# A change to a kernel

A Trainium2 kernel in raw Bass. Each change is traced through the code before it is run; then its result is given, and at the end why.

## The inputs

From the reference program:

~~~python
D_MODEL = 1024
BATCH = 1
SEQ = 256
DEPTH = 1
CTX_LEN = 256
GRID_W = 64
A_HEADS = 4
A_DK = 128
A_DV = 128
A_KW = A_HEADS * A_DK
A_VW = A_HEADS * A_DV
A_CHUNK = 64
B_GROUPS = 4
B_GW = 128
B_W = B_GROUPS * B_GW
B_CHUNK = 2 * GRID_W
D_FF = -(-8 * D_MODEL // (3 * 256)) * 256
N_MOD = 6
EPS = 1e-6
CTX_STATE_COLS = 2 * A_KW + A_VW
SPLIT_IDX = (A_KW, 2 * A_KW, 2 * A_KW + A_VW, 3 * A_KW + A_VW, 3 * A_KW + 2 * A_VW,
             3 * A_KW + 2 * A_VW + B_W, 3 * A_KW + 2 * A_VW + 2 * B_W,
             3 * A_KW + 2 * A_VW + 2 * B_W + D_MODEL)
IN_COLS = 3 * A_KW + 2 * A_VW + 2 * B_W + 2 * D_MODEL
DEPTH_2 = 2
N_MIXERS = 2
N_SB_LAYERS = (DEPTH_2 + 1) // 2
N_MLA_LAYERS = DEPTH_2 // 2
Q_BLOCK = 128
SB_HEADS = 16
SB_HEAD_DIM = D_MODEL // SB_HEADS
MLA_HEADS = 16
MLA_Q_LORA = 256
MLA_KV_LORA = 128
MLA_NOPE_DIM = 64
MLA_ROPE_DIM = 32
MLA_V_DIM = 64
ROPE_THETA = 10000.0
D_FF_2 = 2816
FFN_RESIDUAL_WEIGHT = 0.5
N_NORMS_PER_LAYER = 6
def setup_inputs(seed=0):
    out = dict(first_inputs(seed))
    for name, value in second_inputs(seed + 1).items():
        if name != "x":
            out[name + "_2"] = value
    return out
def setup_inputs(seed=0):
    import zlib
    import numpy as np
    out = dict(_drawn_inputs(seed))
    spreads = {}
    factors = {'ctx': 4.762,
     'c_ctx': 6.229,
     'b_mod': 3.159,
     'g_norm_a': 2.827,
     'ln_v_g': 5.714,
     'ln_v_b': 36.357,
     'b_s': 3.184,
     'mla_q_norm_2': 3.235}
    for name, (base, spread) in spreads.items():
        noise = np.random.default_rng([zlib.crc32(name.encode()), seed]).standard_normal(out[name].shape)
        drawn = base * np.exp(spread * noise) if base else spread * noise
        out[name] = __import__('jax').numpy.asarray(drawn.astype(out[name].dtype))
    for name, factor in factors.items():
        out[name] = (out[name] * factor).astype(out[name].dtype)
    return out
~~~

## The kernel

This version passes the check below. Parts that the changes do not touch are left out, as marked.

~~~python
from contextlib import ExitStack
import concourse.bass as bass
from concourse import mybir
F32 = mybir.dt.float32
F32R = mybir.dt.float32r
I32 = mybir.dt.int32
ALU = mybir.AluOpType
ACT = mybir.ActivationFunctionType
AX = mybir.AxisListType.X
P = 128
T = 256
D = 1024
KD = D // P
# ... lines 14 to 19 left out
C_ID, C_ONE, C_TRI, C_NEG, C_INV, C_SGN, C_SEL, C_END = 0, 128, 256, 384, 640, 641, 642, 644
S_CC, S_BMOD, S_GMIX, S_GFFN, S_GFIN, S_GNA, S_LBG, S_NG2, S_QN, S_KVN, S_END = (
    0, 16, 64, 72, 80, 88, 89, 105, 201, 203, 204)
class Lane:
    def __init__(self, eng, sem):
        self.eng, self.sem, self.n, self.met = eng, sem, 0, {}
    def wait(self, *marks):
        for m in marks:
            if not m:
                continue
            if isinstance(m, list):
                self.wait(*m)
                continue
            sem, value = m
            if self.met.get(id(sem), 0) < value:
                self.met[id(sem)] = value
                self.eng.wait_ge(sem, value)
    def do(self, fn, *marks):
        self.wait(*marks)
        self.n += 1
        fn(self.eng).then_inc(self.sem, 1)
        return self.mark
    def quiet(self, fn, *marks):
        self.wait(*marks)
        fn(self.eng)
# ... lines 45 to 49 left out
        self.t, self.busy = t, []
# ... lines 51 to 53 left out
    def next(self):
        s = self.slots[self.i % len(self.slots)]
        self.i += 1
        return s
def weight_plan():
    plan = [("win", i, 2048, True) for i in range(10)]
# ... lines 60 to 67 left out
    plan += [("up", i, 2048, True) for i in range(FT)]
    plan += [("down", i, 1408, True) for i in range(16)]
    for layer in range(2):
        plan += [("up2", 2 * layer * FT + i, 2048, True) for i in range(FT)]
        plan += [("down2", 2 * layer * 16 + i, 1408, True) for i in range(16)]
        if layer == 0:
            plan += [("sbv", i, 2048, True) for i in range(4)]
            plan += [("sbqk", i, 2048, True) for i in range(8)]
# ... lines 76 to 84 stand in the diff
    return plan
def build(nc, a, out, stop=None):
    plan = weight_plan()
    ctx = ExitStack()
    with ctx:
# ... lines 90 to 92 left out
        def fixed(name, cols, dt=F32, shape=None):
# ... lines 94 to 96 left out
        def sem(name):
            return ctx.enter_context(nc.semaphore(name))
        CST = fixed("CST", C_END)
        SM = fixed("SM", S_END)
        X = fixed("X", KD * T, shape=[P, KD, T])
# ... lines 102 to 106 left out
        MOD = fixed("MOD", 96, shape=[P, 48, 2])
        VEC = fixed("VEC", 64)
# ... lines 109 to 113 left out
        RB = Turn([Slot(fixed(f"RB{i}", T)) for i in range(2)])
        SQ = Turn([Slot(fixed(f"SQ{i}", T)) for i in range(3)])
        ACC = Turn([Slot(fixed(f"ACC{i}", T)) for i in range(2)])
        ss_at = (base[0] + 31) // 32 * 32
        TA = Turn([Slot(fixed(f"TA{i}", T)) for i in range(2)])
        TB = Turn([Slot(fixed(f"TB{i}", T)) for i in range(2)])
        TC = Turn([Slot(fixed(f"TC{i}", T)) for i in range(2)])
        mr_at = (base[0] + 31) // 32 * 32
        COS = fixed("COS", T)
# ... lines 123 to 126 left out
        def ph(name, kb, shape, dt=F32):
            return at(name, shape, PB + int(kb * KB), dt)
        BANKS = Turn([Slot(ctx.enter_context(nc.psum_tensor(f"PS{i}", [P, 512], F32))) for i in range(8)])
        PE = Lane(nc.tensor, sem("s_pe"))
        AC = Lane(nc.scalar, sem("s_act"))
        DV = Lane(nc.vector, sem("s_dve"))
        PO = Lane(nc.gpsimd, sem("s_pool"))
# ... lines 134 to 140 left out
        def load_small(dst, src):
            ins[0] += 16
            AC.quiet(lambda e, d=dst, r=src: e.dma_start(d, r).then_inc(s_in, 16))
            return (s_in, ins[0])
        IDN = CST[:, C_ID:C_ID + 128]
        ONE = CST[:, C_ONE:C_ONE + 128]
# ... lines 147 to 152 left out
        for j, (_, _, _, sp) in enumerate(plan):
# ... lines 154 to 158 left out
        def pump(splits=True):
            moved = True
            while moved:
                moved = False
                j = state["load"]
                if j < len(plan) and (j < NRAW or (j - NRAW) in raw_free):
                    src, i, cols, _ = plan[j]
                    r = j % NRAW
                    SP.quiet(lambda e, r=r, c=cols, s=a[src][i]:
                             e.dma_start(RAW[r][:, 0:c], s).then_inc(s_raw[r], 16),
                             raw_free.get(j - NRAW))
                    loaded[j] = (s_raw[r], 16 * (j // NRAW + 1))
                    state["load"] += 1
                    moved = True
                s = state["split"]
                if splits and s < nsplit:
                    j = at_split[s]
                    if j in loaded and (s < NSPLIT or (s - NSPLIT) in consumed):
                        free = consumed.get(s - NSPLIT)
                        c = plan[j][2]
                        r, h = RAW[j % NRAW], s % NSPLIT
                        for x0, x1 in ((0, c // 2), (c // 2, c)):
                            hi = AC.do(lambda e: e.activation(WH[h][:, x0:x1], r[:, x0:x1], ACT.Copy),
                                       loaded[j], free)
                            lo = DV.do(lambda e: e.tensor_tensor(
                                WL[h][:, x0:x1], r[:, x0:x1], WH[h][:, x0:x1].bitcast(F32), ALU.subtract),
                                hi, free)
                        halves[j] = (WH[h], WL[h], [hi, lo])
                        raw_free[j] = [hi, lo]
                        state["split"] += 1
                        moved = True
        def take(kind):
            j = state["use"]
            assert plan[j][0] == kind, (plan[j], kind)
            state["use"] += 1
            pump()
            if plan[j][3]:
                return j, *halves[j]
            return j, RAW[j % NRAW], None, [loaded[j]]
        def done(j):
            if plan[j][3]:
                consumed[sidx[j]] = PE.mark
            else:
                raw_free[j] = PE.mark
        def mm3(out_, lh, ll, rh, rl, first, last, signal, marks=()):
            PE.wait(*marks)
            PE.quiet(lambda e: e.matmul(out_, lh, rh, start=first, stop=False))
            PE.quiet(lambda e: e.matmul(out_, lh, rl, start=False, stop=False))
            f = lambda e: e.matmul(out_, ll, rh, start=False, stop=last)
            if signal:
                return PE.do(f)
            PE.quiet(f)
            return None
        def project(w, wl, cols, kt, xh, xl, out_, marks):
            for k in range(kt):
                lo, hi_ = cols(k)
                m = mm3(out_, w[:, lo:hi_], wl[:, lo:hi_], xh[:, k, :], xl[:, k, :], k == 0, k == kt - 1,
                        k == kt - 1, marks if k == 0 else ())
            return m
        def pair(kind, xh, xl, ready, kt=KD, marks=()):
            j, w, wl, wm = take(kind)
            b = BANKS.next()
            ms = []
            for t in range(2):
                ms.append(project(w, wl, lambda k, t=t: (k * 256 + t * 128, k * 256 + t * 128 + 128), kt, xh, xl,
                                  b.t[:, t * T:(t + 1) * T], [wm, ready, b.busy]))
            return j, b, [ms[1], ms[1]]
        class ByK:
# ... lines 227 to 230 left out
            def run(self, k, ready):
                xh, xl = self.xh, self.xl
                for (j, w, wl, wm), b in zip(self.got, self.banks):
                    PE.wait(wm, ready, b.busy)
                    for t in range(2):
                        o_ = b.t[:, t * T:(t + 1) * T]
                        if self.tokens:
                            l, ll = (x[:, k, t * P:(t + 1) * P] for x in (xh, xl))
                            rh, rl = (x[:, k * 256:k * 256 + 256] for x in (w, wl))
# ... lines 240 to 243 left out
                        last = k == KD - 1
# ... lines 245 to 253 left out
        def by_k(kinds, xh, xl, ready, tokens=False):
            g = ByK(kinds, xh, xl, tokens)
            for k in range(KD):
                g.run(k, ready[k])
            return g.banks
        def barrier():
            marks = [PE.mark, AC.mark, DV.mark, PO.mark]
            for lane in (PE, AC, DV, PO):
# ... lines 262 to 290 stand in the diff
                               m, rs.busy)
                self.r = DV.do(lambda e: e.reciprocal(rt.t[:, :], rs.t[:, :]), self.m, rt.busy)
                rs.busy = [self.r]
                for t in range(2):
                    self.g = DV.do(lambda e: e.tensor_scalar(dg.t[:, t * P:(t + 1) * P], IDN, rt.t[:, t:t + 1], None,
                                                             ALU.mult), self.r, dg.busy)
                rt.busy = [self.r, self.g]
            def spread(self, copy=True):
                b, dg = self.b, self.dg
                m = PE.do(lambda e: e.matmul(b.t[:, 0:T], ONE, dg.t[:, :], start=True, stop=True), self.g, self.m)
                dg.busy = [m]
                if not copy:
                    return b, m
                rb = RB.next()
                m = AC.do(lambda e: e.activation(rb.t[:, :], b.t[:, 0:T], ACT.Copy), m, rb.busy)
                b.busy = [m]
                return rb, m
            def finish(self, dim):
                self.sums(dim)
                rb, m = self.spread()
                return rb, self.rt, m, self.r
        SP.quiet(lambda e: e.dma_start(SM[:, :], a["small"]).then_inc(s_const, 16))
        SP.quiet(lambda e: e.dma_start(CST[:, :], a["cst"]).then_inc(s_const, 16))
        const = (s_const, 32)
        XC = ph("XC", 80, [P, KD, T])
        FIRST = {}
        for z, i in enumerate((4, 5, 6, 7, 0, 1, 2, 3)):
            t_ = ph(f"MC{i}", 32 + 8 * z if z < 6 else 40 + 8 * z, [P, SLOT])
            if z == 1:
                SP.quiet(lambda e: e.dma_start(X[:, :, :], a["x"]).then_inc(s_x, 16))
# ... lines 321 to 324 left out
        pump(splits=False)
# ... lines 326 to 328 left out
        EPSV = VEC[:, 60:61]
# ... lines 330 to 332 left out
        AC.wait(epsb)
        for lane in (AC, DV, PE):
            lane.wait(const)
# ... lines 336 to 357 left out
        def mods_finish():
            m = None
            while mod_rows:
                i, mr, nr, ready = mod_rows.pop(0)
                b = BANKS.next()
                PE.wait(ready, b.busy)
# ... lines 364 to 374 left out
        def mod_chunk(i, w, wl, wm):
            b = BANKS.next()
            PE.wait(wm, silc, b.busy)
# ... lines 378 to 394 left out
        def mods(n):
            for _ in range(n):
                j, w, wl, wm = take("mod")
                mod_chunk(plan[j][1], w, wl, wm)
                done(j)
                pump()
        HH = ph("HH", 0, [P, KD, T], F32R)
        HL = ph("HL", 8, [P, KD, T], F32R)
# ... lines 403 to 409 left out
        def halves_of(tmp, dh, dl, marks_h=(), marks_l=()):
            h = AC.do(lambda e: e.activation(dh, tmp, ACT.Copy), marks_h)
            low = DV.do(lambda e: e.tensor_tensor(dl, tmp, dh.bitcast(F32), ALU.subtract), h, marks_l)
            return [h, low]
# ... lines 414 to 536 left out
        def plain(dst, kind, col, marks=()):
# ... lines 538 to 577 left out
        def transposed(src, dst, hs, marks, busy=()):
            b = BANKS.next()
            PE.wait(marks, b.busy)
# ... lines 581 to 589 left out
        LG = ph("LG", 16, [P, 4, T])
        PF = ph("PF", 20, [P, 4, T])
# ... lines 592 to 603 left out
        rm = DV.do(lambda e: e.memset(RM[:, :], 1.0), ctx_read)
        rm = DV.do(lambda e: e.memset(RM[:, 0:T:64], 0.0), rm)
        use = {n: [] for n in ("lg", "pf", "dd", "e0", "e1", "qi", "ki", "kd", "kt", "sc", "ss", "av", "hv")}
        def c16(t):
# ... lines 608 to 615 stand in the diff
                       use["lg"])
            k1 = DV.do(lambda e: e.tensor_scalar(F, F, -1.0, 1.0, ALU.mult, ALU.add), a1)
            for h in range(4):
                p1 = DV.do(lambda e: e.tensor_tensor_scan(PF[:, h, :], RM[:, :], LG[:, h, :], 0.0, ALU.mult, ALU.add),
# ... lines 620 to 623 left out
            if dr:
                d2 = DV.do(lambda e: e.tensor_tensor(LG[:, :, :], PF[:, :, :], LG[:, :, :], ALU.subtract), p1)
                B_, bm = LG, d2
            else:
# ... lines 628 to 638 stand in the diff
            use["dd"] = [a6]
            use["lg"] = use["pf"] = [a5, a6, a2, d6]
# ... lines 641 to 647 stand in the diff
            for h in range(4):
                for n in range(4):
                    p0 = 64 * (n % 2)
                    c = h * P + (n // 2) * 64
# ... lines 652 to 668 left out
        def gla_states(dr, u):
            b3 = [BANKS.next() for _ in range(3)]
            PE.wait(u["kt"], [b.busy for b in b3], vm)
# ... lines 672 to 694 left out
        def gla_out(dr, u):
            b2 = [BANKS.next(), BANKS.next()]
            PE.wait(b2[0].busy, b2[1].busy, u["g"], u["d8"], u["pm"])
            for h in range(4):
                for n in range(4):
                    p0, t = 64 * (n % 2), n // 2
                    c = h * P + t * 64
                    z = n if dr == 0 else 3 - n
                    st = S0[:, 4 * dr + h, :] if z == 0 else SS[:, 3 * h + z - 1, :]
                    o_ = b2[n % 2].t[:, c:c + 64]
                    PE.quiet(lambda e: e.matmul(o_, VTX[p0:p0 + 64, t, h * P:(h + 1) * P],
                                                SC[p0:p0 + 64, h, t * 64:t * 64 + 64], start=True, stop=False))
                    f = lambda e: e.matmul(o_, st, QI[:, h, n * 64:n * 64 + 64], start=False, stop=True)
                    m = PE.do(f) if (h == 3 and n == 3) else PE.quiet(f)
            for n in ("sc", "qi", "ss"):
                use[n] = [m]
            for z in range(2):
                v = O[:, :, :].rearrange("p h (t z c) -> p h t z c", t=2, z=2)[:, :, :, z, :]
                s_ = b2[z].t[:, :].rearrange("p (h t c) -> p h t c", h=4, t=2)
                if dr == 0:
                    u["o"] = DV.do(lambda e: e.tensor_copy(v, s_), m)
                else:
                    u["o"] = DV.do(lambda e: e.tensor_tensor(v, v, s_, ALU.add), m, u0["o"])
                b2[z].busy = [u["o"]]
        vb_chunk(0)
        s0m = []
        for dr in range(2):
            b = BANKS.next()
            PE.wait(kcm, b.busy, vm)
            for h in range(4):
                for t in range(2):
                    f = lambda e: e.matmul(b.t[:, h * P:(h + 1) * P], Kc[:, 4 * dr + h, t * P:(t + 1) * P],
                                           VTC[:, t, h * P:(h + 1) * P], start=(t == 0), stop=(t == 1))
                    m = PE.do(f) if (h == 3 and t == 1) else PE.quiet(f)
            s0m.append(DV.do(lambda e: e.tensor_copy(S0[:, 4 * dr:4 * dr + 4, :],
# ... lines 730 to 747 stand in the diff
        mods(2)
        gla_states(1, u1)
        um.append(plain(UU, "win", 2, fc_read))
        mods(1)
        gla_out(1, u1)
        gla_free = [use["lg"], use["dd"], DV.mark]
        gam.append(plain(GA, "win", 0, gla_free))
        om = u1["o"]
        AH = ph("AH", 80, [P, 8, T], F32R)
        AL = ph("AL", 88, [P, 8, T], F32R)
# ... lines 758 to 760 left out
        GU = ph("GU", 48, [P, 4, T])
# ... lines 762 to 772 left out
        PE.wait(m, b.busy)
# ... lines 774 to 779 left out
        b.busy = [m]
# ... lines 781 to 812 left out
        for g in range(4):
            b = BANKS.next()
            PE.wait(d1, row, b.busy)
# ... lines 816 to 819 left out
            ta = TA.next()
            d2 = DV.do(lambda e: e.tensor_tensor(
# ... lines 822 to 824 left out
            d2 = DV.do(lambda e: e.tensor_tensor(GU[:, g, :], GU[:, g, :], ta.t[:, :], ALU.mult), d2, gu)
            ta.busy = [d2]
        gates()
        bh, bl = halves_of(GU[:, :, :], AH[:, 4:8, :], AL[:, 4:8, :], d2)
        gates()
        m3 = AC.do(lambda e: e.activation(GA[:, :, :], GA[:, :, :], ACT.Sigmoid), gam)
        gates()
        mods_finish()
        m3 = AC.do(lambda e: e.activation(GB[:, :, :], GB[:, :, :], ACT.Sigmoid), gbm)
# ... lines 834 to 839 stand in the diff
                for t2 in range(2):
                    b = BANKS.next()
                    for t in range(2):
                        col = (2 * t2 + t) * P
                        m = project(w, wl, lambda k, col=col: (k * 512 + col, k * 512 + col + P), 4,
                                    AH[:, 4 * which:4 * which + 4, :], AL[:, 4 * which:4 * which + 4, :],
                                    b.t[:, t * T:(t + 1) * T], [wm, rd, b.busy])
                    mt = 4 * c + 2 * t2
                    v = b.t[:, :].rearrange("p (a b) -> p a b", a=2)
                    if which == 0:
                        d = DV.do(lambda e, mt=mt, v=v: e.tensor_tensor(MG[:, mt:mt + 2, :], v, GA[:, mt:mt + 2, :],
                                                                        ALU.mult), m, m3)
                        b.busy = [d]
                    else:
                        d = DV.do(lambda e, mt=mt, v=v: e.tensor_tensor(GB[:, mt:mt + 2, :], v, GB[:, mt:mt + 2, :],
                                                                        ALU.mult), m, m3)
# ... lines 856 to 876 stand in the diff
        XH = ph("XH", 0, [P, KD, T], F32R)
        XL = ph("XL", 8, [P, KD, T], F32R)
        GH = ph("GH", 16, [P, FT, T], F32R)
        GL = ph("GL", 38, [P, FT, T], F32R)
        FG = ph("FG", 60, [P, KD, T])
        mf_ = Modulated(X, r2, 40, 24, 0, XH, XL, [vf])
        mf_.run(0, 8)
        hx2 = mf_.ready
        def ffn_up(kind, ready, nn):
            banks = by_k([kind] * 2, XH, XL, ready)
# ... lines 887 to 889 left out
            marks, pend = [], None
            def low_half(c, tc, h):
                low = DV.do(lambda e: e.tensor_tensor(GL[:, c, :], tc.t[:, :], GH[:, c, :].bitcast(F32),
# ... lines 893 to 895 left out
            ms = [None, None]
            for c in range(FT):
                if c < 2:
                    b = banks[c]
                    m = b.done
                    if c == 0:
                        j, b2, m2 = pair(kind, XH, XL, ready[-1])
                        done(j)
                        if nn:
                            rb, rbm = nn.spread()
                elif c == 2:
                    b, m = b2, m2[1]
                else:
                    j, b, ms = pair(kind, XH, XL, ready[-1])
                    done(j)
                    m = ms[1]
                ta, tb, tc = TA.next(), TB.next(), TC.next()
# ... lines 913 to 929 left out
                pend = (c, tc, h)
# ... lines 931 to 934 left out
        def ffn_down(kind, ready, each):
            for mt in range(KD):
                b = BANKS.next()
                for half in range(2):
                    j, w, wl, wm = take(kind)
                    for k in range(11):
                        kk = 11 * half + k
                        m = mm3(b.t[:, 0:T], w[:, k * P:(k + 1) * P], wl[:, k * P:(k + 1) * P], GH[:, kk, :],
                                GL[:, kk, :], kk == 0, kk == 21, k == 10, [wm, ready[kk], b.busy])
                    done(j)
# ... lines 945 to 951 stand in the diff
        def after_first(mt, b, m):
            d = DV.do(lambda e: e.scalar_tensor_tensor(X[:, mt, :], b.t[:, 0:T], MOD[:, 40 + mt, 0:1], X[:, mt, :],
                                                       ALU.mult, ALU.add), m)
            b.busy = [d]
            nf.add(X[:, mt, :], d)
        ffn_down("down", up_ready, after_first)
        def G2(layer, i, k):
            c = S_NG2 + (layer * 6 + i) * 8 + k
            return SM[:, c:c + 1]
# ... lines 961 to 979 stand in the diff
            def each(mt, src, m):
                g = G2H(layer, i, mt) if half else G2(layer, i, mt)
                marks["sq"] = n.add(src, m)
                marks[mt] = AC.do(lambda e: e.activation(FG[:, mt, :], src, ACT.Copy, scale=g), m)
                return [marks[mt], marks["sq"]]
            return n, marks, each
        def residual(n, marks, layer, i):
            n.sums(D)
            rb, rbm = n.spread(copy=False)
            nn = Norm(PO) if layer is not None else None
            last, pend = [], None
            def low_half(k, h):
                low = DV.do(lambda e: e.scalar_tensor_tensor(XL[:, k, :], X[:, k, :], G2(layer, i, k),
                                                             XH[:, k, :].bitcast(F32), ALU.mult, ALU.subtract), h)
                last.append([h, low])
            def scaled(k):
                ta = TA.next()
# ... lines 997 to 1000 left out
            for k in range(KD):
                ta, d0 = nxt
# ... lines 1003 to 1006 left out
                if layer is not None:
# ... lines 1008 to 1011 left out
                    pend = (k, h)
# ... lines 1013 to 1026 left out
        def project_out(kind, AHt, ALt, rd, layer, group):
            AC.quiet(lambda e: e.preload_act_table_set("sqrt_and_others"))
            n, marks, each = collect(layer, 3, False)
            for c in range(4):
                if c < len(group.banks):
                    b = group.banks[c]
                    m = b.done
                else:
                    j, b, ms = pair(kind, AHt, ALt, rd[-1])
                    done(j)
# ... lines 1037 to 1043 stand in the diff
        VT = ph("VT", 16, [P, 2, 1024])
        OH = ph("OH", 24, [P, 8, T], F32R)
        OL = ph("OL", 32, [P, 8, T], F32R)
        QK = Turn([Slot(ph(f"QK{i}", 40 + 2 * i, [P, 2, T])) for i in range(2)])
# ... lines 1048 to 1054 left out
        vts = []
# ... lines 1056 to 1058 left out
        rt, rtm = n2.rt, n2.r
        for c in range(4):
            if c < 2:
                b, m = vb[c], vb[c].done
            else:
                j, w, wl, wm = take("sbv")
# ... lines 1065 to 1068 left out
                if c == 2:
                    rb, rbm = n2.spread()
# ... lines 1071 to 1076 left out
        rt.busy = [v]
        def sb_scores(qk, e_, ready):
# ... lines 1079 to 1081 left out
            PE.wait(ready, b.busy)
# ... lines 1083 to 1106 left out
        def sb_mid(b, sp, g):
            PE.wait(g, nu)
# ... lines 1109 to 1125 left out
        def sb_back(ob, h, aw, g):
            p0 = 64 * (h % 2)
            PE.wait(g, vts, ob.busy if h % 2 == 0 else [])
# ... lines 1129 to 1148 left out
        for pr in range(10):
# ... lines 1150 to 1176 left out
            pump()
        n, marks = project_out("sbo", OH, OL, oready, 0, group)
        n2, xs = residual(n, marks, 0, 4)
        n, marks = ffn2(0, False, xs, n2)
        n2, xs = residual(n, marks, 1, 0)
        rope = rope_tables()
        n, marks = ffn2(1, True, xs, n2)
        n2, xs = residual(n, marks, 1, 2)
# ... lines 1185 to 1191 stand in the diff
        KF = ph("KF", 67, [P, 16, T])
        SW = Turn([Slot(ph(f"SW{i}", 83 + 4 * i, [P, 4, T])) for i in range(2)])
# ... lines 1194 to 1294 stand in the diff
            PE.quiet(lambda e: e.matmul(b.t[:, 0:128], QF[0:96, h, 0:P], KF[0:96, h, 0:P], start=True, stop=False,
                                        skip_group_check=True))
            PE.quiet(lambda e: e.matmul(b.t[:, 128:384], QF[0:96, h, P:T], KF[0:96, h, :], start=False, stop=False,
                                        skip_group_check=True))
            PE.quiet(lambda e: e.matmul(b.t[:, 0:128], IDN, NEGM[:, P:2 * P], start=False, stop=False,
                                        skip_group_check=True))
            m = PE.do(lambda e: e.matmul(b.t[:, 256:384], IDN, NEGM[:, P:2 * P], start=False, stop=True,
                                         skip_group_check=True))
# ... lines 1303 to 1320 left out
        def mla_mid(sx, d):
            b = BANKS.next()
            PE.wait(d, b.busy)
# ... lines 1324 to 1331 left out
        def mla_back(ob, h, pt, c):
            p0 = 64 * (h % 2)
            PE.wait(c, vts, ob.busy if h % 2 == 0 else [])
            v = lambda t: VT1[:, t, h * 64:h * 64 + 64]
            PE.quiet(lambda e: e.matmul(ob.t[p0:p0 + 64, 0:256], v(0), pt.t[:, 0:256], start=True, stop=False,
                                        skip_group_check=True))
            m = PE.do(lambda e: e.matmul(ob.t[p0:p0 + 64, 128:256], v(1), pt.t[:, 256:384], start=False, stop=True,
                                         skip_group_check=True))
            pt.busy = [m]
            return m
        oready = []
        sc, ex, dv, pt_ = {}, {}, {}, {}
# ... lines 1344 to 1353 stand in the diff
                ex[h + 2] = mla_exp(*sc.pop(h + 2))
            if 0 <= h + 1 < 16:
                dv[h + 1] = mla_divide(*ex.pop(h + 1))
            if 0 <= h < 16:
                pt_[h] = mla_mid(*dv.pop(h))
# ... lines 1359 to 1370 left out
        n, marks = project_out("mlao", OH, OL, oready, 1, group)
        n2, xs = residual(n, marks, 1, 4)
        n, marks = ffn2(1, False, xs, n2)
        _, last = residual(n, marks, None, None)
        SP.quiet(lambda e: e.dma_start(out, X[:, :, :]).then_inc(s_out, 16), last)
        SP.wait((s_out, 16))
def kernel(**inputs):
# ... lines 1378 to 1383 left out
    def cols(w, n):
        K, N = w.shape
        return con(w.reshape(K // P, P, N // n, n).transpose(2, 1, 0, 3)).reshape(N // n, P, K // P * n)
# ... lines 1387 to 1405 left out
    cst[:, C_INV] = np.tile(inv, 8)
    cst[:, C_SGN] = np.tile(np.repeat([-1.0, 1.0], 16), 4)
    cst[0:4, C_SEL:C_SEL + 2] = np.tile(np.eye(2), (2, 1))
    cc = np.stack([vec(g["c"][0]), vec(g["c_ctx"])], axis=2).reshape(P, 16)
    small = np.concatenate(
        [cc, vec(g["b_mod"][0]), vec(g["g_mix"][0]), vec(g["g_ffn"][0]), vec(g["g_final"]), vec(g["g_norm_a"][0]),
         vec(g["lb_gamma"].reshape(-1)), vec(g["norm_g_2"].reshape(-1)), vec(g["mla_q_norm_2"][0]),
# ... lines 1413 to 1419 stand in the diff
        "cst": cst,
        "small": small,
        "x": g["x"][0].T.reshape(KD, P, T).transpose(1, 0, 2),
        "ctx": g["ctx"][0].T.reshape(KD, P, T).transpose(1, 0, 2),
        "rows": np.concatenate([g["ln_v_g"], g["ln_v_b"], g["b_s"].reshape(1, 512)], axis=0),
# ... lines 1425 to 1430 left out
        "wo": cols(g["w_o"][0], 256),
        "up": paired(g["w_up"][0]),
        "down": down(g["w_down"][0]),
        "up2": np.concatenate([paired(w) for w in wu2], axis=0),
        "down2": np.concatenate([down(w) for w in wd2], axis=0),
        "sbv": cols(sb[:, 2048:3072], 256),
        "sbqk": paired(sb[:, 0:2048]),
# ... lines 1438 to 1444 stand in the diff
    }
    nc = _bacc.Bacc("TRN2", target_bir_lowering=False, num_devices=1)
    arrays, aps = {}, {}
    for name, v in arr.items():
# ... lines 1449 to 1456 left out
~~~

## The check

Each version is built for the chip and then run in the instruction-level simulator with its race detector on. The run must end, and the outputs must be finite and agree with the reference within bounds. A version can fail by a data race, a semaphore race, a deadlock, NaN or inf, wrong values, a read of memory that it has not written, or a refusal by the build. The simulator fills memory that was never written with NaN and refuses most reads of bytes that still belong to an earlier tile.

## Change 1, to the kernel above

~~~diff
--- before.py
+++ after.py
@@ -76,9 +76,7 @@
             plan += [("sbo", i, 2048, True) for i in range(4)]
         else:
             plan += [("mla0", 0, 2048, True), ("mla1", 0, 2048, True)]
-            plan += [("mla2", 0, 1024, True)]
-            plan += [("mlakv", 0, 2048, True)]
-            plan += [("mlaq", i, 1536, True) for i in range(2)]
+            plan += [("mlaq", 0, 1536, True), ("mlakv", 0, 2048, True), ("mlaq", 1, 1536, True)]
             plan += [("mlao", i, 2048, True) for i in range(4)]
         plan += [("up2", (2 * layer + 1) * FT + i, 2048, True) for i in range(FT)]
         plan += [("down2", (2 * layer + 1) * 16 + i, 1408, True) for i in range(16)]
@@ -262,29 +260,35 @@
                 lane.wait(*marks)
         class Norm:
             def __init__(self, lane=DV):
-                self.acc, self.n, self.last, self.lane = ACC.next(), 0, None, lane
+                self.acc, self.n, self.last, self.lane, self.pend = ACC.next(), 0, None, lane, None
             def add(self, src, marks):
-                q = SQ.next() if self.n else self.acc
-                dst = q.t
-                m = AC.do(lambda e: e.activation(dst[:, 0:T], src, ACT.Square), marks, q.busy)
+                q = self.acc if self.n == 0 else SQ.next()
+                m = AC.do(lambda e: e.activation(q.t[:, 0:T], src, ACT.Square), marks, q.busy)
+                self.gather()
                 if self.n:
-                    acc = self.acc.t
-                    self.last = self.lane.do(lambda e: e.tensor_tensor(acc[:, :], acc[:, :], dst[:, :], ALU.add),
-                                             m, self.last)
-                    q.busy = [self.last]
+                    self.pend = (q, m)
                 else:
                     self.last = m
                 self.n += 1
                 return m
+            def gather(self):
+                if self.pend:
+                    acc, (q, m) = self.acc.t, self.pend
+                    self.last = self.lane.do(lambda e: e.tensor_tensor(acc[:, :], acc[:, :], q.t[:, :], ALU.add),
+                                             m, self.last)
+                    q.busy = [self.last]
+                    self.pend = None
             def sums(self, dim):
                 acc, b = self.acc.t, BANKS.next()
                 self.b = b
-                PE.wait(self.last, b.busy, const)
-                for t in range(2):
-                    f = lambda e: e.matmul(b.t[:, t:t + 1], acc[:, t * P:(t + 1) * P], ONE[:, 0:1],
-                                           start=True, stop=True)
-                    m = PE.do(f) if t else PE.quiet(f)
-                self.acc.busy = [m]
+                PE.wait(self.last, self.pend[1], b.busy, const)
+                sq = self.pend[0].t
+                for src, z in ((acc, 0), (sq, 1)):
+                    for t in range(2):
+                        f = lambda e: e.matmul(b.t[:, t:t + 1], src[:, t * P:(t + 1) * P], ONE[:, 0:1],
+                                               start=(z == 0 and t == 0), stop=(z == 1), skip_group_check=True)
+                        m = PE.do(f) if z + t == 2 else PE.quiet(f)
+                self.acc.busy = self.pend[0].busy = [m]
                 rs, self.rt, self.dg = RS.next(), RT.next(), DG.next()
                 rt, dg = self.rt, self.dg
                 self.m = AC.do(lambda e: e.activation(rs.t[:, :], b.t[:, 0:2], ACT.Sqrt, bias=EPSV, scale=1.0 / dim),
@@ -608,8 +612,7 @@
             return t[:, :, :].rearrange("p h (n c) -> p (h n) c", c=64)
         def bc(v, n=64):
             return v.unsqueeze(2).to_broadcast([P, v.shape[1], n])
-        def gla_terms(dr, first):
-            u = {}
+        def gla_terms(dr, u, first):
             hs = slice(4 * dr, 4 * dr + 4)
             F = FX[:, hs, :]
             a1 = AC.do(lambda e: e.activation(LG[:, :, :], F, ACT.Ln), [fmark[(0, i)] for i in range(8)], first,
@@ -628,11 +631,13 @@
                 B_, bm = PF, p1
             d3 = DV.do(lambda e: e.tensor_tensor(c16(DD), c16(B_), bc(HV), ALU.subtract), d1, bm, use["dd"])
             use["hv"] = [d3]
+            yield
             sg = 1.0 if dr == 0 else -1.0
             a3 = AC.do(lambda e: e.activation(E0[:, :, :], DD[:, :, :], ACT.Exp, scale=sg), d3, use["e0"], first)
             a4 = AC.do(lambda e: e.activation(E1[:, :, :], DD[:, :, :], ACT.Exp, scale=-sg), d3, use["e1"])
             d4 = DV.do(lambda e: e.tensor_tensor(QI[:, :, :], Q[:, :, :], E0[:, :, :], ALU.mult), a3, qm, use["qi"])
             u["d5"] = DV.do(lambda e: e.tensor_tensor(KI[:, :, :], F, E1[:, :, :], ALU.mult), a4, k1, use["ki"])
+            yield
             d6 = DV.do(lambda e: e.tensor_tensor(c16(DD), bc(tot), c16(B_), ALU.subtract), a3, a4)
             a5 = AC.do(lambda e: e.activation(E0[:, :, :], B_[:, :, :], ACT.Exp), d4, bm)
             a6 = AC.do(lambda e: e.activation(E1[:, :, :], DD[:, :, :], ACT.Exp), u["d5"], d6)
@@ -641,7 +646,7 @@
             eq, ek = (E0, E1) if dr == 0 else (E1, E0)
             u["d7"] = DV.do(lambda e: e.tensor_tensor(KD_[:, :, :], F, ek[:, :, :], ALU.mult), a5, a6, use["kd"], first)
             u.update(d4=d4, a2=a2, eq=eq, am=[a5, a6])
-            return u
+            yield
         def gla_scores(dr, u, first):
             b = BANKS.next()
             PE.wait(u["d4"], u["d5"], b.busy)
@@ -730,18 +735,26 @@
                                                      b.t[:, :].rearrange("p (a b) -> p a b", a=4)), m))
             b.busy = [s0m[-1]]
         ctx_done = [m, s0m[1]]
-        u0 = gla_terms(0, ctx_done)
+        ogm, um, gam, gbm = [], [], [], []
+        u0, u1 = {}, {}
+        terms = gla_terms(0, u0, ctx_done)
+        next(terms)
         vb_chunk(1)
-        ogm, um, gam, gbm = [], [], [], []
-        mods(2)
+        next(terms)
+        mods(1)
+        next(terms)
+        mods(1)
         ogm.append(plain(OG, "win", 0, fc_read))
         gla_scores(0, u0, ctx_done)
         mods(2)
         gla_states(0, u0)
+        terms = gla_terms(1, u1, [])
+        next(terms)
         ogm.append(plain(OG, "win", 2, fc_read))
+        gla_out(0, u0)
+        next(terms)
         mods(1)
-        gla_out(0, u0)
-        u1 = gla_terms(1, [])
+        next(terms)
         mods(1)
         um.append(plain(UU, "win", 0, fc_read))
         gla_scores(1, u1, [])
@@ -834,6 +847,7 @@
         MG = ph("MG", 32, [P, 8, T])
         MH = ph("MH", 48, [P, 8, T], F32R)
         ML = ph("ML", 56, [P, 8, T], F32R)
+        mgs = []
         for which, (kind, g_, rd) in enumerate((("wpa", GA, [ah, al]), ("wpb", GB, [bh, bl]))):
             for c in range(2):
                 j, w, wl, wm = take(kind)
@@ -856,21 +870,28 @@
                         b.busy = [d]
                         d = DV.do(lambda e, mt=mt: e.tensor_tensor(MG[:, mt:mt + 2, :], MG[:, mt:mt + 2, :],
                                                                    GB[:, mt:mt + 2, :], ALU.add), d)
-                        mh, ml = halves_of(MG[:, mt:mt + 2, :], MH[:, mt:mt + 2, :], ML[:, mt:mt + 2, :], d)
+                        mg = halves_of(MG[:, mt:mt + 2, :], MH[:, mt:mt + 2, :], ML[:, mt:mt + 2, :], d)
+                        mgs += [mg, mg]
                 done(j)
                 pump()
+        AC.quiet(lambda e: e.preload_act_table_set("sqrt_and_others"))
         n2 = Norm()
+        banks = by_k(["wo"] * 2, MH, ML, mgs)
         for c in range(4):
-            j, b, ms = pair("wo", MH, ML, [mh, ml])
-            done(j)
+            if c < 2:
+                b, m = banks[c], banks[c].done
+            else:
+                j, b, ms = pair("wo", MH, ML, [])
+                done(j)
+                m = ms[1]
             for t in range(2):
                 mt = 2 * c + t
-                d = DV.do(lambda e, mt=mt, t=t: e.scalar_tensor_tensor(
-                    X[:, mt, :], b.t[:, t * T:(t + 1) * T], MOD[:, 16 + mt, 0:1], X[:, mt, :], ALU.mult, ALU.add),
-                    ms[t])
+                d = DV.do(lambda e: e.scalar_tensor_tensor(
+                    X[:, mt, :], b.t[:, t * T:(t + 1) * T], MOD[:, 16 + mt, 0:1], X[:, mt, :], ALU.mult, ALU.add), m)
                 n2.add(X[:, mt, :], d)
             b.busy = [d]
-            pump()
+            if c < 3:
+                pump()
         vf = scale_of(40, S_GFFN, 32, 0, [])
         n2.sums(D)
         r2 = n2.spread(copy=False)
@@ -945,7 +966,8 @@
                     if half == 0:
                         pump()
                 each(mt, b, m)
-                pump()
+                if mt < KD - 1:
+                    pump()
         up_ready = ffn_up("up", hx2, None)
         AC.quiet(lambda e: e.preload_act_table_set("sqrt_and_others"))
         nf = Norm()
@@ -961,19 +983,24 @@
         def G2H(layer, i, k):
             c = (layer * 6 + i) * 8 + k
             return NG2H[:, c:c + 1]
-        def next_halves(k, layer, i, d):
-            h = AC.do(lambda e: e.activation(XH[:, k, :], X[:, k, :], ACT.Copy, scale=G2(layer, i, k)), d)
-            return DV.do(lambda e: e.scalar_tensor_tensor(XL[:, k, :], X[:, k, :], G2(layer, i, k),
-                                                          XH[:, k, :].bitcast(F32), ALU.mult, ALU.subtract), h)
-        r = nf.finish(D)
-        n2 = Norm()
-        xs = []
+        nf.sums(D)
+        rb, rbm = nf.spread(copy=False)
+        n2 = Norm(PO)
+        xs, pend = [], None
+        def low_first(k, h):
+            low = DV.do(lambda e: e.scalar_tensor_tensor(XL[:, k, :], X[:, k, :], G2(0, 0, k),
+                                                         XH[:, k, :].bitcast(F32), ALU.mult, ALU.subtract), h)
+            xs.append([h, low])
         for k in range(KD):
-            d = DV.do(lambda e, k=k: e.scalar_tensor_tensor(X[:, k, :], X[:, k, :], SM[:, S_GFIN + k:S_GFIN + k + 1],
-                                                            r[0].t[:, :], ALU.mult, ALU.mult), r[2])
-            xs.append(next_halves(k, 0, 0, d))
+            d = DV.do(lambda e: e.scalar_tensor_tensor(X[:, k, :], X[:, k, :], SM[:, S_GFIN + k:S_GFIN + k + 1],
+                                                       rb.t[:, 0:T], ALU.mult, ALU.mult), rbm)
+            h = AC.do(lambda e: e.activation(XH[:, k, :], X[:, k, :], ACT.Copy, scale=G2(0, 0, k)), d)
             n2.add(X[:, k, :], d)
-        r[0].busy = [d]
+            if pend:
+                low_first(*pend)
+            pend = (k, h)
+        low_first(*pend)
+        rb.busy = [d]
         def collect(layer, i, half):
             n = Norm()
             marks = {}
@@ -1037,7 +1064,8 @@
                     m = ms[1]
                 for t in range(2):
                     b.busy = each(2 * c + t, b.t[:, t * T:(t + 1) * T], m)
-                pump()
+                if c < 3:
+                    pump()
             return n, marks
         n, marks = ffn2(0, True, xs, n2)
         n2, xs = residual(n, marks, 0, 2)
@@ -1185,7 +1213,10 @@
         VT1 = ph("VT1", 16, [P, 2, 1024])
         OH = ph("OH1", 24, [P, 8, T], F32R)
         OL = ph("OL1", 32, [P, 8, T], F32R)
-        CQ = ph("CQ", 40, [P, 5, T])
+        CQ = ph("CQ", 40, [P, T])
+        LM = ph("LM", 41, [P, 20])
+        RL = ph("RL", 42, [P, 2, T])
+        DL = ph("DL", 104, [P, 4, P])
         CH = ph("CH", 45, [P, 3, T], F32R)
         CL = ph("CL", 48, [P, 3, T], F32R)
         QF = ph("QF", 51, [P, 16, T])
@@ -1194,101 +1225,119 @@
         SM_ = Turn([Slot(ph(f"SX{i}", 91 + 1.5 * i, [P, 384])) for i in range(5)])
         PT = Turn([Slot(ph(f"PT{i}", 98.5 + 1.5 * i, [P, 384])) for i in range(3)])
         MX = Turn([Slot(ph(f"MX{i}", 103 + 0.125 * i, [P, 8])) for i in range(6)])
-        cq = []
-        mb = by_k(["mla0", "mla1"], XH, XL, xs)
-        n2.sums(D)
-        j, w, wl, wm = take("mla2")
-        b = BANKS.next()
-        m = project(w, wl, lambda k: (k * P, k * P + P), KD, XH, XL, b.t[:, 0:T], [wm, b.busy])
-        done(j)
-        rb, rbm = n2.spread()
-        for c in range(3):
-            if c < 2:
-                bb, mm = mb[c], mb[c].done
-            else:
-                bb, mm = b, m
-            for t in range(2 if c < 2 else 1):
-                d = DV.do(lambda e: e.tensor_tensor(CQ[:, 2 * c + t, :], bb.t[:, t * T:(t + 1) * T], rb.t[:, :],
-                                                    ALU.mult), mm, rbm)
-                cq.append(d)
-            bb.busy = [d]
-        pump()
-        rb.busy = [d]
-        nq = Norm()
-        nq.add(CQ[:, 0, :], cq[0])
-        nq.add(CQ[:, 1, :], cq[1])
-        rq = nq.finish(256)
-        nk = Norm()
-        nk.add(CQ[:, 2, :], cq[2])
-        rk = nk.finish(128)
-        for t in range(3):
-            g = SM[:, S_QN + t:S_QN + t + 1]
-            rr = rq if t < 2 else rk
-            ta = TA.next()
-            d = DV.do(lambda e, t=t, g=g, rr=rr: e.scalar_tensor_tensor(ta.t[:, :], CQ[:, t, :], g, rr[0].t[:, :],
-                                                                        ALU.mult, ALU.mult), rr[2], ta.busy)
-            ch = halves_of(ta.t[:, :], CH[:, t, :], CL[:, t, :], d)
-            ta.busy = [*ch]
-            rr[0].busy = [d]
         R4 = slice(64, 96)
         swap = [(i + 16) % 32 for i in range(32)]
-        def rotate(dst, n, marks, eng=None):
+        def rotate(dst, n, marks):
             sw = SW.next()
             d = DV.do(lambda e: e.stream_shuffle(sw.t[R4, 0:n, :], dst, swap), marks, sw.busy)
+            d2 = PO.do(lambda e: e.tensor_tensor(dst, dst, COS[R4, :].unsqueeze(1).to_broadcast([32, n, T]), ALU.mult),
+                       d, rope)
             d1 = DV.do(lambda e: e.tensor_tensor(sw.t[R4, 0:n, :], sw.t[R4, 0:n, :],
                                                  SIN[R4, :].unsqueeze(1).to_broadcast([32, n, T]), ALU.mult), d, rope)
-            d2 = DV.do(lambda e: e.tensor_tensor(dst, dst, COS[R4, :].unsqueeze(1).to_broadcast([32, n, T]), ALU.mult),
-                       d)
             d3 = DV.do(lambda e: e.tensor_tensor(dst, dst, sw.t[R4, 0:n, :], ALU.add), d1, d2)
             sw.busy = [d3]
             return d3
-        kr = rotate(CQ[R4, 3:4, :], 1, cq[3])
-        krc = AC.do(lambda e: e.activation(KF[R4, :, :], CQ[R4, 3, :].unsqueeze(1).to_broadcast([32, 16, T]),
-                                           ACT.Copy), kr)
-        j, w, wl, wm = take("mlakv")
-        kfm = {}
-        for h2 in range(8):
-            b = BANKS.next()
-            for e_ in range(2):
-                h = 2 * h2 + e_
-                m = mm3(b.t[:, e_ * T:(e_ + 1) * T], w[:, h * P:(h + 1) * P], wl[:, h * P:(h + 1) * P],
-                        CH[:, 2, :], CL[:, 2, :], True, True, True, [wm, ch, b.busy])
-            c = AC.do(lambda e, h2=h2: e.activation(KF[0:64, 2 * h2:2 * h2 + 2, :],
-                                                    b.t[0:64, :].rearrange("p (a b) -> p a b", a=2), ACT.Copy), m)
-            b.busy = [c]
-            kfm[h2] = c
-        vts = []
-        for t in range(2):
-            for g in range(4):
-                b = BANKS.next()
-                vv = lambda w_, g=g: w_[:, g * 512:(g + 1) * 512].rearrange("p (a b) -> p a b", a=4)[:, :, 64:128]
-                m = mm3(b.t[:, 0:256].rearrange("p (a b) -> p a b", a=4), CH[:, 2, t * P:(t + 1) * P],
-                        CL[:, 2, t * P:(t + 1) * P], vv(w), vv(wl), True, True, True, [b.busy])
-                c = DV.do(lambda e, t=t, g=g: e.tensor_copy(VT1[:, t, g * 256:(g + 1) * 256], b.t[:, 0:256]), m)
-                b.busy = [c]
-                vts.append(c)
-        done(j)
-        pump()
+        mb = by_k(["mla0", "mla1"], XH, XL, xs)
+        n2.sums(D)
+        raw = [mb[t // 2].t[:, (t % 2) * T:(t % 2 + 1) * T] for t in range(4)]
+        ch = []
+        for t in range(3):
+            g = SM[:, S_QN + t:S_QN + t + 1]
+            h = AC.do(lambda e: e.activation(CH[:, t, :], raw[t], ACT.Copy, scale=g), mb[t // 2].done)
+            low = DV.do(lambda e: e.scalar_tensor_tensor(CL[:, t, :], raw[t], g, CH[:, t, :].bitcast(F32), ALU.mult,
+                                                         ALU.subtract), h)
+            ch.append([h, low])
+        sq = [SQ.next() for _ in range(3)]
+        for t in range(3):
+            m = AC.do(lambda e: e.activation(sq[t].t[:, :], raw[t], ACT.Square), mb[t // 2].done, sq[t].busy)
+        bl = BANKS.next()
+        PE.wait(m, bl.busy)
+        for z, t in ((z, t) for z in range(3) for t in range(2)):
+            c = t + 2 * (z // 2)
+            f = lambda e: e.matmul(bl.t[:, c:c + 1], sq[z].t[:, t * P:(t + 1) * P], ONE[:, 0:1],
+                                   start=(z + t == 0), stop=(z > 0), skip_group_check=True)
+            m = PE.do(f) if z + t == 3 else PE.quiet(f)
+        for z in sq:
+            z.busy = [m]
+        rt2 = n2.rt.t[:, :].unsqueeze(1).to_broadcast([P, 2, 2])
+        L2 = lambda i: LM[:, 4 * i:4 * i + 4].rearrange("p (a b) -> p a b", a=2)
+        for z, dim in ((0, 256), (1, 128)):
+            d = DV.do(lambda e: e.scalar_tensor_tensor(LM[:, 2 * z:2 * z + 2], bl.t[:, 2 * z:2 * z + 2], 1.0 / dim,
+                                                       n2.rt.t[:, :], ALU.mult, ALU.mult), m, n2.r)
+        d = DV.do(lambda e: e.tensor_tensor(L2(1), L2(0), rt2, ALU.mult), d)
+        m = AC.do(lambda e: e.activation(LM[:, 8:12], LM[:, 4:8], ACT.Sqrt, bias=EPSV, scale=1.0), d)
+        d = DV.do(lambda e: e.reciprocal(LM[:, 12:16], LM[:, 8:12]), m)
+        rl = DV.do(lambda e: e.tensor_tensor(L2(4), L2(3), rt2, ALU.mult), d)
+        n2.rt.busy = n2.rt.busy + [rl]
+        for z in range(4):
+            dg = DV.do(lambda e: e.tensor_scalar(DL[:, z, :], IDN, LM[:, 16 + z:17 + z], None, ALU.mult), rl)
         MSC = 1.0 / 96 ** 0.5
-        qfm = {}
-        def mla_q(c):
-            j, w, wl, wm = take("mlaq")
+        qfm, kfm, q_open = {}, {}, []
+        def q_products(c, jw):
+            j, w, wl, wm = jw
             for h2 in range(4):
                 b = BANKS.next()
                 for e_ in range(2):
                     o = (2 * h2 + e_) * 96
                     m = project(w, wl, lambda k, o=o: (k * 768 + o, k * 768 + o + 96), 2, CH, CL,
-                                b.t[0:96, e_ * T:(e_ + 1) * T], [wm, b.busy])
-                hh = 8 * c + 2 * h2
-                q = AC.do(lambda e, hh=hh: e.activation(QF[0:96, hh:hh + 2, :],
-                                                        b.t[0:96, :].rearrange("p (a b) -> p a b", a=2), ACT.Copy), m)
-                b.busy = [q]
-                if h2 % 2:
-                    r_ = rotate(QF[R4, hh - 2:hh + 2, :], 4, q)
-                    for x in range(hh - 2, hh + 2):
-                        qfm[x] = [r_, q]
+                                b.t[0:96, e_ * T:(e_ + 1) * T], [wm, ch[0:2], b.busy])
+                q_open.append((8 * c + 2 * h2, b, m))
             done(j)
-            pump()
+        def q_scaled():
+            hh, b, m = q_open.pop(0)
+            q = DV.do(lambda e: e.tensor_tensor(QF[0:96, hh:hh + 2, :],
+                                                b.t[0:96, :].rearrange("p (a b) -> p a b", a=2),
+                                                RL[0:96, 0:1, :].to_broadcast([96, 2, T]), ALU.mult), m, rlm)
+            b.busy = [q]
+            if hh % 4:
+                r_ = rotate(QF[R4, hh - 2:hh + 2, :], 4, q)
+                for x in range(hh - 2, hh + 2):
+                    qfm[x] = [r_, q]
+        q_products(0, take("mlaq"))
+        rb, rbm = n2.spread()
+        m = PE.do(lambda e: e.matmul(bl.t[:, :], ONE, DL[:, :, :].rearrange("p a b -> p (a b)"), start=True,
+                                     stop=True), dg)
+        rlm = AC.do(lambda e: e.activation(RL[:, :, :], bl.t[:, :].rearrange("p (a b) -> p a b", a=2), ACT.Copy), m)
+        bl.busy = [rlm]
+        kr = DV.do(lambda e: e.tensor_tensor(CQ[:, :], raw[3], rb.t[:, :], ALU.mult), rbm)
+        rb.busy = [kr]
+        mb[0].busy = mb[1].busy = [kr, m]
+        kr = rotate(CQ[R4, :].unsqueeze(1), 1, kr)
+        krc = AC.do(lambda e: e.activation(KF[R4, :, :], CQ[R4, :].unsqueeze(1).to_broadcast([32, 16, T]),
+                                           ACT.Copy), kr)
+        jkv, w, wl, wm = take("mlakv")
+        def k_heads(h2):
+            b = BANKS.next()
+            for e_ in range(2):
+                h = 2 * h2 + e_
+                m = mm3(b.t[:, e_ * T:(e_ + 1) * T], w[:, h * P:(h + 1) * P], wl[:, h * P:(h + 1) * P],
+                        CH[:, 2, :], CL[:, 2, :], True, True, True, [wm, ch[2], b.busy])
+            kfm[h2] = DV.do(lambda e: e.tensor_tensor(KF[0:64, 2 * h2:2 * h2 + 2, :],
+                                                      b.t[0:64, :].rearrange("p (a b) -> p a b", a=2),
+                                                      RL[0:64, 1:2, :].to_broadcast([64, 2, T]), ALU.mult), m, rlm)
+            b.busy = [kfm[h2]]
+        k_heads(0)
+        q_scaled()
+        k_heads(1)
+        q_scaled()
+        vts = []
+        for t in range(2):
+            for g in range(4):
+                b = BANKS.next()
+                vv = lambda w_: w_[:, g * 512:(g + 1) * 512].rearrange("p (a b) -> p a b", a=4)[:, :, 64:128]
+                m = mm3(b.t[:, 0:256].rearrange("p (a b) -> p a b", a=4), CH[:, 2, t * P:(t + 1) * P],
+                        CL[:, 2, t * P:(t + 1) * P], vv(w), vv(wl), True, True, True, [b.busy])
+                c = AC.do(lambda e: e.activation(VT1[:, t, g * 256:(g + 1) * 256], b.t[:, 0:256], ACT.Copy,
+                                                 scale=LM[:, 18 + t:19 + t]), m, rl)
+                b.busy = [c]
+                vts.append(c)
+            if t == 0:
+                q_scaled()
+        q_scaled()
+        for h2 in range(2, 8):
+            k_heads(h2)
+        done(jkv)
+        pump()
         def mla_scores(h):
             b = BANKS.next()
             PE.wait(qfm[h], kfm[h // 2], krc, b.busy)
@@ -1344,10 +1393,12 @@
         group = None
         for h in range(-3, 19):
             if h == -3:
-                mla_q(0)
                 AC.quiet(lambda e: e.preload_act_table_set("exp_and_others"))
-            if h == 2:
-                mla_q(1)
+            if h == 1:
+                q_products(1, take("mlaq"))
+                pump()
+            if 1 <= h <= 4:
+                q_scaled()
             if 0 <= h + 3 < 16:
                 sc[h + 3] = mla_scores(h + 3)
             if 0 <= h + 2 < 16:
@@ -1413,7 +1464,7 @@
          vec(g["mla_kv_norm_2"][0])], axis=1)
     sb = g["sb_w_in_2"][0]
     mla = g["mla_w_in_2"][0]
-    mla = np.concatenate([mla[:, 0:384]] + [mla[:, 384:416]] * 8, axis=1)
+    mla = np.concatenate([mla[:, 0:384]] + [mla[:, 384:416]] * 4, axis=1)
     wu2 = g["ffn_w_in_2"].reshape(4, D, 2 * FT * P)
     wd2 = g["ffn_w_out_2"].reshape(4, FT * P, D)
     arr = {
@@ -1438,7 +1489,6 @@
         "sbo": cols(g["sb_w_out_2"][0], 256),
         "mla0": cols(mla[:, 0:256], 256),
         "mla1": cols(mla[:, 256:512], 256),
-        "mla2": cols(mla[:, 512:640], 128),
         "mlakv": cols(g["mla_w_ukv_2"][0], 2048),
         "mlaq": cols(g["mla_w_uq_2"][0], 768),
         "mlao": cols(g["mla_w_out_2"][0], 256),
~~~

### Trace

1. Hunks in order.
 - Plan: "mla2" goes; mlaq 0 now precedes mlakv.
 - Norm: the last square stays in `pend`; `sums` does four one-column matmuls.
 - gla_terms becomes a generator writing LG, PF, DD, E0, E1, QI, KI, KD_. Its call sites interleave with mods, plain and gla_out.
 - "wo": first two chunks through by_k on `mgs`; some pumps become conditional.
 - After "down": `nf.spread(copy=False)`, read from PSUM; XL halves deferred.
 - MLA: CQ shrinks, LM, RL, DL appear; products of unnormalised halves, scaled afterwards; banks mb, bl, q_open; `q_products`, `q_scaled`, `k_heads`.
 - Head loop: second `q_products` at h == 1, `q_scaled` at h 1 to 4.
 - Host: kr columns repeated 4 times, mla2 array removed.

2. Plan against takes. by_k takes mla0 and mla1, then `take("mlaq")`, `take("mlakv")`, and at h == 1 `take("mlaq")`. The plan lists that same order. Host width is 384 + 128 = 512 columns, so `mla[:, 256:512]` exists and raw[3] holds four copies of kr; CQ[R4] reads rows 64 to 95, one copy. The names agree.

3. Norm: can `self.pend` be None in `sums`? Each printed user adds eight times: the first goes to ACC, the others set pend, and each add gathers the previous one first. After the eighth, seven squares are in ACC and the eighth is in pend. The nq and nk norms with one or two adds are removed. In the matmuls, z=0,t=0 has start=True and clears the bits of the bank; column 1 then finds its bit clear and overwrites; z=1 adds on both columns. The Trainium skill's PSUM page gives exactly this overwrite-or-add rule. `m` comes from z+t == 2, which is only z=1,t=1, the last. `PE.wait(self.last, self.pend[1], ...)` covers both operands, and both slots get busy = [m]. Sound.

4. GLA generator. Each instance has three yields and three `next` calls, so nothing is skipped. The second instance's first part rewrites LG, PF, DD before gla_out(0), guarded by `use["lg"]` and `use["dd"]`, set in the third part of the first instance. Its second part writes QI under `use["qi"]`; `gla_out(0, u0)` sets that one line before that `next`. `u["d5"]` is filled in part 2 and `u["d7"]`, `u["d4"]` in part 3, before gla_scores(1). Some guards lie in left-out lines; no verdict rests on them.

5. "wo". For which == 1, c = 0,1 and t2 = 0,1 give four pairs, each appended twice: mgs has 8 entries, matching ready[k] for k 0 to 7. The later `pair("wo", MH, ML, [])` has no ready mark, but PE has already waited on mgs[7]; the lane's waits are in program order. Closed.

6. After "down": rb is the norm's bank; X is written from it with one PSUM and one SBUF tensor input, legal on VectorE. `rb.busy = [d]` with d the last reader releases the bank. XL is written after h, and xs gets eight entries.

7. MLA statistics. `bl` columns: z=0,1 go to c = t, z=2 to c = t + 2; start only at z+t == 0; columns 2 and 3 find clear bits. `m` is z=2,t=1. LM[16:20] holds the combined factors; 16 and 17 for q, 18 and 19 for kv, matching `LM[:, 18 + t:19 + t]`. DL is 4·128·4 = 2048 bytes at 104 KB; MX ends at 103.625 KB + 32 bytes, below it. RL is 42 to 44 KB, CH begins at 45. The end of the region is in left-out lines.

8. rotate: PO multiplies dst in place after shuffle d; DVE multiplies sw; d3 waits d1 and d2. dst and sw are SBUF, so GpSimd is legal. No fault there.

9. BANKS has eight slots, handed out in turn with no check except the `b.busy` that the taker waits on. Numbering from the MLA start: by_k with two kinds takes two, mb[0] = 1, mb[1] = 2; `n2.sums(D)` takes 3; `bl` takes 4; `q_products(0, ...)` takes 5, 6, 7, 8 and stores them in q_open without setting busy. All eight are then in use.

10. Next takes. k_heads(0) takes slot 1, with busy [kr, m]. The readers of slot 1 are the CH/CL and Square operations; the DVE ones precede kr, and PE waited for the last square before the bl matmuls. Ordered. q_scaled #1 reads slot 5 and sets `b.busy = [q]`. k_heads(1) takes slot 2. q_scaled #2 releases slot 6.

11. V loop, t=0: g=0 takes slot 3 (busy set in `spread`), g=1 slot 4 (`bl.busy = [rlm]`), g=2 slot 5, g=3 slot 6, both already given busy by q_scaled. After g=3, `if t == 0: q_scaled()` reads slot 7. t=1: g=0 takes slot 7, busy [q]. g=1 takes slot 8. Has slot 8 been scaled? The fourth `q_scaled()` stands after the whole t loop. So slot 8's busy is still what it was before q_products.

12. Does anything else hold PE back? The t=1,g=1 mm3 has marks `[b.busy]`; these are stale and passed when q_products took the slot. PE's other recent waits are g=0's: the third q_scaled's q, a DVE mark earlier than the fourth. So PE writes slot 8, columns 0:256, on 128 partitions with start=True, over the q products of heads 6 and 7's bank before their DVE read is even issued in code order.

13. Does the reader wait for that write? q_scaled #4 waits `m` (the old q product) and `rlm`. DVE has neither a PE mark from the V matmul nor the AC mark of its copy; the V copy runs on ACT. Hence the DVE read of slot 8 and PE's write, and ACT's read, are unordered. Head 6's q in columns 0:256 may also be replaced by V products. The skill's PSUM page says that engines on one bank and quadrant at once collide, with no arbitration.

14. Could the bank count differ by one? An extra bank in by_k would only move the clash to another unscaled or unreleased slot; `for (j, w, wl, wm), b in zip(self.got, self.banks)` pairs one bank with each of two kinds. pump, take and rotate take none. The count stands.

15. Head loop: at h=1 four banks are taken and one scaled; scores and mid at h=1 and 2 take about four or five more, by when two are released; the third and fourth are released at h=3 and 4 ahead of scores. From the printed lines no clash is certain there; the `ob` takes are left out.

16. Ranking: the slot 8 reuse exists on every schedule, with PE writing and DVE reading unordered. Wrong q for head 6 would be the value consequence, but the race detector should report the unordered access first.

Verdict before the run: it fails with a data race (chance of passing: 7 in 100).

### Result

The version failed with a data race.

~~~text
PsumBankConflict: PSUM bank conflict (core 0): DVE READ(PS1) and the earlier Activation READ(PS1) both use PSUM bank 1, partitions 0-31, and nothing orders them: the earlier instruction is Activation instruction #992 and engine DVE is only synchronized with Activation instructions through #988.
Prior Instruction I-15926 : ACT Activation wait:S[s_pool]>=170 out=[dt.float32@SQ2_77_set:[[256, 128], [1, 256]]] in=[dt.float32@PS1_set+256:[[512, 128], [1, 256]], 0, 1, 0] func=ActivationFunctionType.Square  update:S[s_act]++1
Current Instruction I-15916 : DVE TensorScalarPtr wait:S[s_act]>=983 out=[dt.float32r@CL_15760_set:[[768, 128], [1, 256]]] in=[dt.float32@PS1_set:[[512, 128], [1, 256]], dt.float32@SM_50_set+201:[[204, 128], [1, 1]], dt.float32@CH_15759_set:[[768, 128], [1, 256]]] op0=AluOpType.mult reverse0=False op1=AluOpType.subtract reverse1=False apply_transpose=False is_tensor_scalar_addr=False is_scalar_tensor_tensor=True is_tensor_tensor_scan=False negate_second_output=False  update:S[s_dve]++1
~~~

## Trying a fix

The DVE read of PS1 from column 0 writes CL and is `low` for t = 0; it waits only for `h`, `s_act` >= 983, which synchronizes DVE through Activation #988. Activation #992 is the Square of `raw[1]`, PS1+256, into SQ2. `raw[0]` and `raw[1]` share `mb[0]`, so the column ranges differ but the bank does not. The change's statistics lines read `raw` on ACT while `low` reads it on DVE. The copy of `raw[1]` is exposed too, as is `raw[2]`'s pair in `mb[1]`. The lows need a mark after every ACT read; the last Square's `m` supplies one. Separately, step 12's slot 8 needs its `q_scaled` before the second V group. The head loop's four open banks are likely exposed likewise, since `ob` takes are left out; they are scaled by h = 2.

~~~diff
--- before.py
+++ after.py
@@ -1245,10 +1245,13 @@
             g = SM[:, S_QN + t:S_QN + t + 1]
             h = AC.do(lambda e: e.activation(CH[:, t, :], raw[t], ACT.Copy, scale=g), mb[t // 2].done)
-            low = DV.do(lambda e: e.scalar_tensor_tensor(CL[:, t, :], raw[t], g, CH[:, t, :].bitcast(F32), ALU.mult,
-                                                         ALU.subtract), h)
-            ch.append([h, low])
+            ch.append([h])
         sq = [SQ.next() for _ in range(3)]
         for t in range(3):
             m = AC.do(lambda e: e.activation(sq[t].t[:, :], raw[t], ACT.Square), mb[t // 2].done, sq[t].busy)
+        for t in range(3):
+            g = SM[:, S_QN + t:S_QN + t + 1]
+            low = DV.do(lambda e: e.scalar_tensor_tensor(CL[:, t, :], raw[t], g, CH[:, t, :].bitcast(F32), ALU.mult,
+                                                         ALU.subtract), m)
+            ch[t].append(low)
         bl = BANKS.next()
         PE.wait(m, bl.busy)
@@ -1334,5 +1337,5 @@
             if t == 0:
                 q_scaled()
-        q_scaled()
+                q_scaled()
         for h2 in range(2, 8):
             k_heads(h2)
@@ -1398,5 +1401,6 @@
                 q_products(1, take("mlaq"))
                 pump()
-            if 1 <= h <= 4:
+            if 1 <= h <= 2:
+                q_scaled()
                 q_scaled()
             if 0 <= h + 3 < 16:
~~~

All ACT reads of both `mb` banks now precede the three lows, and `kr` follows them on DVE, so those banks pass from PE to ACT to DVE. The fourth `q_scaled` gives slot 8 a fresh busy mark before V reuses it, and the head loop releases its four banks within two iterations. No tile or semaphore is added. The remaining risk is a later fault in the head loop or a left-out bank reader that the first conflict hid. Chance of passing: 73 in 100.

The patched version passed the check.

The run confirms the ordering of the `mb` readers, though the patched version was not run on a chip. The patch cures the fault. It orders slightly more than the rule asks, since the lows of `mb[0]` also wait for `raw[2]`'s Square in the other bank. The two `q_scaled` hunks were not tested alone, and the head-loop one guesses at left-out `ob` lines, so no run shows that either was needed.

## Why change 1 failed

The deciding rule is on the PSUM page of the Trainium skill: two engines may not access one bank and 32-partition quadrant at once, two reads included. Before the change DVE alone read these banks, scaling them into `CQ`, and ACT worked from SBUF. On hardware, overlapping ScalarE and VectorE reads were measured to raise `PSUM_COLLISION` on 20 of 20 executes, with mostly wrong data.

The trace in hindsight. The verdict of a data race was right, but its place was not: steps 11 to 13 rested it on slot 8 in the V loop. Step 10 listed "the CH/CL and Square operations" as readers of slot 1, but ordered them only against PE's reuse, not against each other. Step 16 is false in "should report the unordered access first": the run stopped at an earlier place. The slot 8 reuse follows from the printed lines if by_k takes one bank per kind, its constructor being left out; no run showed it. The patched version lacks it, since the fourth `q_scaled` now precedes the V groups of t = 1. Steps 4 and 15 lean on left-out guards and `ob` lines.

To carry over. When a change makes a second engine access a PSUM bank, check every pair of accesses by different engines to the same bank and 32-partition quadrant for an ordering, two reads and disjoint columns included, not only the readers against the next PE write.
